# A change to a kernel

A Trainium2 kernel in raw Bass. Each change is traced through the code before it is run; then its result is given, and at the end why.

## The inputs

From the reference program:

~~~python
D_MODEL = 1024
BATCH = 1
SEQ = 256
DEPTH = 1
MEM_LEN = 256
EPS = 1e-6
NEG_INF = -1e30
BIG = 1e30
GLA_HEADS = 4
GLA_DK = 64
GLA_DV = 128
GLA_RANK = 16
GLA_TAU = 16.0
GLA_CHUNK = 64
NSA_HEADS = 8
NSA_KV_GROUPS = 2
NSA_HPG = NSA_HEADS // NSA_KV_GROUPS
NSA_DH = 64
CMP_BLOCK = 32
CMP_STRIDE = 16
CMP_HIDDEN = 128
SLC_BLOCK = 64
SLC_TOPK = 16
WINDOW = 512
Q_BLOCK = 128
REL_BUCKETS = 32
REL_MAX_DIST = 2048
XA_HEADS = 4
XA_DH = D_MODEL // XA_HEADS
PEER_HEADS = 8
PEER_NKEYS = 128
PEER_EXPERTS = PEER_NKEYS * PEER_NKEYS
PEER_TOPK = 16
PEER_DKEY = 128
PEER_TOKEN_CHUNK = 128
IN_SIZES = (GLA_HEADS * GLA_DK, GLA_HEADS * GLA_DK, GLA_HEADS * GLA_DV, GLA_HEADS * GLA_DV, GLA_RANK,
            NSA_HEADS * NSA_DH,
            NSA_KV_GROUPS * NSA_DH, NSA_KV_GROUPS * NSA_DH,
            NSA_KV_GROUPS * NSA_DH, NSA_KV_GROUPS * NSA_DH,
            NSA_KV_GROUPS * NSA_DH, NSA_KV_GROUPS * NSA_DH,
            NSA_HEADS * 3)
IN_COLS = sum(IN_SIZES)
def setup_inputs(seed=0):
    out = dict(first_inputs(seed))
    for name, value in second_inputs(seed + 1).items():
        if name != "x":
            out[name + "_2"] = value
    return out
def setup_inputs(seed=0):
    import zlib
    import numpy as np
    out = dict(_drawn_inputs(seed))
    spreads = {}
    factors = {'cmp_pos_k': 3.948,
     'norm_xattn': 5.137,
     'norm_mem': 4.408,
     'norm_mix_g_2': 4.223,
     'hgrn_lb_logits_2': 7.907,
     'hgrn_norm_g_2': 21.767,
     'hyena_conv_b_2': 27.736,
     'filt_b1_2': 7.199,
     'filt_freq1_2': 8.0,
     'filt_b2_2': 5.998,
     'filt_freq2_2': 27.942,
     'filt_decay_2': 4.368,
     'norm_ffn_g_2': 31.128,
     'norm_final_g_2': 22.975,
     'norm_ffn': 4.978}
    for name, (base, spread) in spreads.items():
        noise = np.random.default_rng([zlib.crc32(name.encode()), seed]).standard_normal(out[name].shape)
        drawn = base * np.exp(spread * noise) if base else spread * noise
        out[name] = jnp.asarray(drawn.astype(out[name].dtype))
    for name, factor in factors.items():
        out[name] = (out[name] * factor).astype(out[name].dtype)
    return out
~~~

## The kernel

This version passes the check below. Parts that the changes do not touch are left out, as marked.

~~~python
import itertools
from contextlib import ExitStack
from typing import NamedTuple
import concourse.bass as bass
from concourse import mybir
import numpy as np
T, D, P = 256, 1024, 128
NT, KD = T // P, D // P
EPS = 1e-6
NEG_INF = -1e30
GLA_H, GLA_DK, GLA_RANK = 4, 64, 16
GLA_TAU = 16.0
# ... lines 13 to 18 left out
PEER_H, NKEYS, TOPK = 8, 128, 16
HG_H = 8
# ... lines 21 to 24 left out
GROUP = 4
# ... lines 26 to 58 left out
    c["reset"] = np.tile((np.arange(T) % P != 0).astype(f), (P, 1))
# ... lines 60 to 79 left out
    def once(self):
        self.counter.sent += self.counter.by
        assert self.counter.sent == self.value, (self.counter.name, self.counter.sent, self.value)
        return self.counter.handle, self.counter.by
class Signal:
    def __init__(self, name, handle, by=1):
        self.name, self.handle, self.by, self.counted, self.sent = name, handle, by, 0, 0
    def next(self):
        self.counted += self.by
        return Mark(self, self.counted)
class Seq:
    def __init__(self, e):
        self.e, self.passed = e, {}
# ... lines 93 to 98 left out
    phases = 1
# ... lines 100 to 103 left out
    def scalar(self, q):
        pass
    def vector(self, q):
        pass
    def pool(self, q):
        pass
# ... lines 110 to 136 left out
def together(main, filler, every):
    for n, _ in enumerate(main):
        if n % every == 0:
            next(filler, None)
class Parts:
    def __init__(self, high, low, whole=None):
        self.high, self.low, self.marks, self.free = high, low, [None] * KD, None
        self.whole, self.whole_free = whole, None
# ... lines 145 to 149 left out
        self.nc, self.ctx, self.dram = nc, ctx, dram
# ... lines 151 to 161 left out
        self.whole = False
# ... lines 163 to 169 left out
    def mark(self, name):
        return self.sig(name).next()
    def sb(self, name, shape, ctx=None, dtype=F32):
        return (ctx or self.ctx).enter_context(self.nc.sbuf_tensor(name, shape, dtype))
    def bank(self, b, n=1):
        return self.psum[:, 512 * b:512 * (b + n)]
    def plan(self, step):
        self.steps.append(step)
        return step
# ... lines 179 to 181 left out
    def load(self, out, src, after=()):
# ... lines 183 to 200 left out
    def channels(self, src, acts, evac):
        self.submit(src, lambda unit: self.plan(Channels(self, unit, acts, evac)))
    def tokens(self, srcs, acts, cols, evac):
        whole = Tokens(self, acts, cols, srcs.shape[0], evac)
# ... lines 205 to 211 left out
    def __init__(self, c, out, src, after=()):
        slot = c.n_small % len(c.small_before)
        self.out, self.src, self.after = out, src, tuple(after) + tuple(c.fence) + (c.small_before[slot],)
# ... lines 215 to 227 left out
        self.unit.whole, self.unit.slot, self.unit.ready = self.ring, slot, c.landed[slot].next()
# ... lines 229 to 237 left out
        u.part, u.whole = part, None
# ... lines 239 to 243 left out
        u.ready = c.mark("weights_low_by_" + self.low_by)
# ... lines 245 to 248 left out
    def scalar(self, q):
        q.wait_ge(self.landed, self.part_free)
        q.e.activation(self.high, self.ring, ACT.Copy).then_inc(*self.rounded.once())
# ... lines 252 to 280 left out
        self.marks = list(acts.marks)
        self.done = c.mark("multiplied")
# ... lines 283 to 301 left out
    def scalar(self, q):
        self.evac.scalar(q, self.out, self.done)
    def vector(self, q):
        self.evac.vector(q, self.out, self.done)
    def pool(self, q):
        self.evac.pool(q, self.out, self.done)
class LateChannels(Channels):
    phases = 2
# ... lines 310 to 312 left out
    def scalar(self, q):
        yield
        self.evac.scalar(q, self.out, self.done)
    def vector(self, q):
        yield
        self.evac.vector(q, self.out, self.done)
    def pool(self, q):
        yield
        self.evac.pool(q, self.out, self.done)
def late_channels(c, srcs, acts, evac, make_norm, beside=()):
# ... lines 323 to 337 left out
    def __init__(self, c, acts, cols, n_units, evac):
        self.acts, self.cols, self.n_units, self.n_k, self.evac = acts, cols, n_units, KD // n_units, evac
class TokenUnit(Step):
    def __init__(self, c, whole, unit, n):
        self.whole, self.unit, self.n = whole, unit, n
# ... lines 343 to 346 left out
        self.marks = list(whole.acts.marks)
        self.done = c.mark("multiplied")
# ... lines 349 to 361 left out
        whole, w, acts = self.whole, self.weights, self.whole.acts
# ... lines 363 to 377 left out
    def scalar(self, q):
        if self.final:
            for i in range(NT):
                self.evacs[i].scalar(q, self.whole.out[i], self.done)
class Evac:
    def scalar(self, q, out, done):
        pass
    def vector(self, q, out, done):
        pass
    def pool(self, q, out, done):
        pass
class Keep(Evac):
    def __init__(self, dst, func=ACT.Copy, scale=1.0, after=()):
        self.dst, self.func, self.scale, self.after = dst, func, scale, after
    def out_of_psum(self, c):
        self.kept = c.mark("kept")
        c.last_kept = self.kept
        return self.kept
    def scalar(self, q, out, done):
        q.wait_ge(done, *self.after)
        q.e.activation(self.dst, out, self.func, bias=0.0, scale=self.scale).then_inc(*self.kept.once())
class Late(Evac):
    def __init__(self, dst, scale, c):
        self.dst, self.scale, self.c = dst, scale, c
    def out_of_psum(self, c):
        self.scaled = c.last_kept = c.mark("late_scaled")
        return self.scaled
    def vector(self, q, out, done):
        q.wait_ge(done)
        q.e.scalar_tensor_tensor(out=self.dst, in0=out, scalar=self.scale, in1=self.c.rms, op0=ALU.mult,
                                 op1=ALU.mult).then_inc(*self.scaled.once())
class AddToH(Evac):
    def __init__(self, c, h, n, squares):
        self.h, self.n, self.c, self.squares = h[:, n, :], n, c, squares
    def out_of_psum(self, c):
# ... lines 413 to 415 left out
    def vector(self, q, out, done):
        q.wait_ge(done)
        q.e.tensor_tensor(self.h, self.h, out, ALU.add).then_inc(*self.added.once())
    def pool(self, q, out, done):
        self.square.pool(q)
class Square(Step):
    def __init__(self, c, squares, k, x, after):
        self.out, self.x, self.after = squares.work[:, k, :], x, after
        self.extra = squares.free
        self.squared = squares.marks[k] = c.mark("squared")
    def pool(self, q):
        q.wait_ge(*self.after, *self.extra)
        q.e.tensor_tensor(self.out, self.x, self.x, ALU.mult).then_inc(*self.squared.once())
class Squares:
    def __init__(self, work, free=()):
        self.work, self.marks, self.free = work, [None] * KD, tuple(free)
# ... lines 432 to 440 left out
        last = q.e.matmul(self.out, self.ones, self.squares, start=self.k == 0, stop=self.k == KD - 1)
# ... lines 442 to 446 left out
        self.mean, self.root, self.ready = c.mark("mean_square"), c.mark("root"), c.mark("rstd")
# ... lines 448 to 455 left out
    def scalar(self, q):
        q.wait_ge(self.mean)
        q.e.activation(self.tmp, self.tmp, ACT.Sqrt).then_inc(*self.root.once())
class SquareGained(Step):
    def __init__(self, c, out, k, x, gain, after):
        self.out, self.x, self.gain, self.after = out[:, k, :], x, gain[:, k:k + 1], tuple(after)
        self.squared = c.mark("head_squared")
    def scalar(self, q):
        q.wait_ge(*self.after)
        q.e.activation(self.out, self.x, ACT.Square, bias=0.0, scale=self.gain).then_inc(*self.squared.once())
# ... lines 466 to 474 left out
        last = q.e.matmul(self.out, self.ones, self.squares, start=self.k == 0, stop=self.k == KD - 1)
# ... lines 476 to 479 left out
        self.c, self.tmp, self.both = c, tmp, both
        self.summed = [c.summed, c.summed_gained]
        self.mean, self.root, self.ready = c.mark("mean_square"), c.mark("root"), c.mark("rstd")
# ... lines 483 to 500 left out
    def __init__(self, c, x, gain, tmp, k):
        self.x, self.gain, self.tmp = x[:, k, :], gain[:, k:k + 1], tmp
    def vector(self, q):
        q.e.scalar_tensor_tensor(out=self.x, in0=self.x, scalar=self.gain, in1=self.tmp, op0=ALU.mult, op1=ALU.mult)
class NormalizeChunk(Step):
    def __init__(self, c, x, gain, out, tmp, parts, k):
        self.x, self.gain, self.out, self.tmp = x[:, k, :], gain[:, k:k + 1], out[:, k, :], tmp
        self.high, self.low, self.parts_free = parts.high[:, k, :], parts.low[:, k, :], parts.free
        self.normed, self.rounded, self.ready = c.mark("normed"), c.mark("acts_high"), c.mark("acts_low")
        parts.marks[k] = self.ready
# ... lines 511 to 515 left out
    def scalar(self, q):
        q.wait_ge(self.parts_free, self.normed)
        q.e.activation(self.high, self.out, ACT.Copy).then_inc(*self.rounded.once())
class GainedActs(Step):
    def __init__(self, c, x, gain, parts, k, after=()):
        self.x, self.gain, self.high, self.low = x, gain[:, k:k + 1], parts.high[:, k, :], parts.low[:, k, :]
        self.after, self.parts_free = tuple(after), parts.free
        self.rounded, self.ready = c.mark("acts_high"), c.mark("acts_low")
        parts.marks[k] = self.ready
    def scalar(self, q):
        q.wait_ge(self.parts_free, *self.after)
        q.e.activation(self.high, self.x, ACT.Identity, bias=0.0, scale=self.gain).then_inc(*self.rounded.once())
# ... lines 528 to 532 left out
    def __init__(self, c, x, gain, out, tmp, parts=None, after=()):
        self.x, self.gain, self.out, self.tmp, self.parts, self.after = x, gain, out, tmp, parts, tuple(after)
# ... lines 535 to 568 left out
    def __init__(self, c, x, parts, k, after=()):
        self.x, self.high, self.low, self.after = x, parts.high[:, k, :], parts.low[:, k, :], tuple(after)
        self.parts_free = parts.free
        self.rounded, self.ready = c.mark("acts_high"), c.mark("acts_low")
        parts.marks[k] = self.ready
    def scalar(self, q):
        q.wait_ge(self.parts_free, *self.after)
        q.e.activation(self.high, self.x, ACT.Copy).then_inc(*self.rounded.once())
    def vector(self, q):
        q.wait_ge(self.rounded)
        q.e.tensor_tensor(self.low, self.x, self.high.bitcast(F32), ALU.subtract).then_inc(*self.ready.once())
class Barrier(Step):
    def __init__(self, c):
        self.drained = {role: c.mark(role + "_drained") for role in ("tensor", "scalar", "vector", "pool")}
        c.fence = tuple(self.drained.values())
# ... lines 584 to 586 left out
    def scalar(self, q):
        q.e.drain().then_inc(*self.drained["scalar"].once())
        q.wait_ge(*self.drained.values())
    def vector(self, q):
        q.e.drain().then_inc(*self.drained["vector"].once())
        q.wait_ge(*self.drained.values())
    def pool(self, q):
        q.e.drain().then_inc(*self.drained["pool"].once())
        q.wait_ge(*self.drained.values())
def settle(c, q, role, ins):
    m = c.mark(role + "_settled")
    ins.then_inc(*m.once())
    q.wait_ge(m)
# ... lines 600 to 604 left out
    def __init__(self, c, xn, xr):
        self.xn, self.xr, self.marks = xn, xr, list(xn.marks)
        self.turned = xr.marks = [c.mark("reversed") for _ in range(KD)]
# ... lines 608 to 612 left out
class GateInputs(Step):
    phases = 3
    def __init__(self, c, whole, normed, small_w, small_came, glr, gates, w2, w2_came, gate):
        self.c, self.whole, self.small_w, self.glr, self.gates = c, whole, small_w, glr, gates
# ... lines 617 to 627 left out
        c, whole = self.c, self.whole
# ... lines 629 to 662 left out
    def __init__(self, c, gate, za, z_kept):
        self.c, self.gate, self.za, self.z_kept = c, gate, za, z_kept
        self.logged, self.ready = c.mark("gla_gate_log"), c.mark("gla_gate_ready")
# ... lines 666 to 676 left out
    def __init__(self, c, at, b, gate, ready):
        self.c, self.at, self.b, self.gate, self.ready, self.reset = c, at, b, gate, ready, c.reset[:, :]
        self.cleared, self.scanned = c.mark("gla_scores_cleared"), c.mark("gla_scanned")
    def pool(self, q):
        q.e.memset(self.at, 0.0).then_inc(*self.cleared.once())
# ... lines 682 to 686 left out
class GlaLevel(Step):
# ... lines 688 to 690 left out
        self.phases = 5 if m else 2
# ... lines 692 to 700 left out
    def vector(self, q):
        c, g, m = self.c, self.g, self.m
        if m:
            eu = g.e[:, self.u, :, :]
            bb, ee = halves(g.b[:, :, :], m), halves(eu, m)
# ... lines 706 to 757 left out
class HeadNorm(Step):
    phases = 5
    def __init__(self, c, o, hd, b, sq, tmp, tmp_free, gain, gated, ready):
        self.c, self.b, self.gain, self.ready = c, b, gain, tuple(ready)
# ... lines 762 to 781 left out
    def vector(self, q):
# ... lines 783 to 785 left out
        q.e.tensor_scalar(self.tmp, self.c.bank(self.b)[:, 0:T], 1.0 / P, EPS, ALU.mult, ALU.add).then_inc(
# ... lines 787 to 795 left out
class GlaHead(Step):
    phases = 6
# ... lines 798 to 800 left out
        self.mixed, self.taken = c.mark("gla_mixed"), c.mark("gla_taken")
# ... lines 802 to 805 left out
    def tensor(self, q):
# ... lines 807 to 811 left out
        q.e.matmul(c.bank(u)[:, P:T], vh[:, 1, :], g.at[:, r, j, 1, :], start=False, stop=True).then_inc(
# ... lines 813 to 820 left out
    def vector(self, q):
        yield
        yield from self.norm.vector(q)
class Gla:
    pass
def gla(c, ctx, q, k, gate, gate_ready, projected, v, values, gr, out_gain, o, finish_gates):
    g = Gla()
    g.q, g.k, g.v, g.projected, g.values = q, k, v, projected, values
# ... lines 829 to 832 left out
    g.at = c.sb("gla_scores", [P, 2, 2, NT, P], ctx)
    g.across = c.sb("gla_scores_across", [P, 2, 2, P], ctx)
    start = c.plan(GlaStart(c, g.at[:, :, :, :, :], g.b, gate, gate_ready))
    g.cleared, g.scanned = start.cleared, start.scanned
    g.operands_free, g.kept = [(), ()], None
    yield from pipeline(c, [lambda u, n=n, m=m: GlaLevel(c, g, n, m, u) for n, m in enumerate([P] + LEVELS + [0])], 2)
# ... lines 839 to 841 left out
    gated_ready = finish_gates()
    yield from pipeline(c, [lambda u, h=h: GlaHead(c, g, h, u, sq, tmp, tmp_free, out_gain, gr, o, gated_ready)
                            for h in range(GLA_H)], GLA_H)
class SwapGroups(Step):
    def __init__(self, c, kv, projected):
        self.c, self.kv, self.after = c, kv, list(projected)
# ... lines 848 to 858 left out
        self.after = [swap.swapped, pos_came] + list(swap.after)
        self.ready = c.mark("cmp_blocks")
# ... lines 861 to 874 left out
        self.c, self.raw, self.n, self.last, self.blocks, self.col = c, raw, n, n == n_units - 1, blocks, col
        self.ready, self.b, self.bank_free = ready, b, bank_free
# ... lines 877 to 892 left out
        self.ready = c.mark("cmp_hidden")
# ... lines 894 to 898 left out
def compress(c, s, kv, projected):
    srcs = [c.dram["cmp_k_w1"], c.dram["cmp_v_w1"]]
    after = list(projected) + [s.swap_came]
# ... lines 902 to 917 left out
    keys = c.plan(CompressedKeys(c, s.w2, s.w2_came, s.hid[:, 0, :, :], s.hid[:, 1, :, :], [hidden], s.k_cmp[:, :],
# ... lines 919 to 941 left out
class CompressedKeys(Step):
# ... lines 943 to 950 left out
    def tensor(self, q):
# ... lines 952 to 956 left out
        last.then_inc(*self.keys.once())
# ... lines 958 to 964 left out
    def vector(self, q):
        c, early = self.c, P // CMP_STRIDE - 1
        q.wait_ge(self.keys)
# ... lines 968 to 971 left out
class BranchGates(Step):
    def __init__(self, c, sig, gates, gates_kept, cmp_coef):
        self.c, self.sig, self.gates, self.gates_kept, self.cmp_coef = c, sig, gates, gates_kept, cmp_coef
        self.sigmoid, self.ready = c.mark("nsa_gate_sigmoid"), c.mark("nsa_gate_ready")
    def scalar(self, q):
        q.wait_ge(self.gates_kept)
        q.e.activation(self.sig[:, :, :], self.gates, ACT.Sigmoid).then_inc(*self.sigmoid.once())
# ... lines 979 to 983 left out
class Attend(Step):
    phases = 6
# ... lines 986 to 1007 left out
    def tensor(self, q):
        c, s, i, n, b0 = self.c, self.s, self.i, self.n, self.b0
        q_i = slice(P * i, P * i + P)
        q.wait_ge(*s.projected, *self.bank_free)
# ... lines 1012 to 1018 left out
        else:
            rows = slice(64 * self.g, 64 * self.g + 64)
            keys = s.kv[("ks", "kw")[self.branch]]
# ... lines 1022 to 1040 left out
    def vector(self, q):
# ... lines 1042 to 1066 left out
        q.wait_ge(s.gates_ready)
# ... lines 1068 to 1096 left out
class NsaOutputs(Step):
    phases = 5
# ... lines 1099 to 1158 left out
def nsa(c, ctx, s, q, kv, vt, o, projected, values, room):
# ... lines 1160 to 1168 left out
    first, second = chains
# ... lines 1170 to 1174 left out
def first_mixer(c, h, xn, work, tmp, mem_kv, spare):
    with ExitStack() as ctx:
# ... lines 1177 to 1193 left out
        gates = c.sb("nsa_gates", [P, NT, 24], ctx)
# ... lines 1195 to 1197 left out
        with ExitStack() as inner:
# ... lines 1199 to 1218 left out
            projected = [c.last_kept]
# ... lines 1220 to 1268 left out
        filler = projections()
# ... lines 1270 to 1315 left out
class AttendMemory(Step):
    phases = 6
# ... lines 1318 to 1329 left out
    def tensor(self, q):
        c, x, b = self.c, self.x, self.b
        tile = slice(P * self.i, P * self.i + P)
        q.wait_ge(*x.projected, *self.bank_free)
# ... lines 1334 to 1389 left out
    def scalar(self, q):
        self.split.scalar(q)
    def vector(self, q):
        self.split.vector(q)
# ... lines 1394 to 1421 left out
class Route(Step):
    phases = 3
# ... lines 1424 to 1460 left out
    def scalar(self, q):
# ... lines 1462 to 1472 left out
        q.e.activation(self.gates, self.gates, ACT.Exp).then_inc(*self.powers.once())
# ... lines 1474 to 1489 left out
    def vector(self, q):
        c, r = self.c, self.r
        heads = range(PEER_H)
# ... lines 1493 to 1513 left out
        q.e.tensor_tensor(self.gates, r.top, over(r.top[:, :, 0], TOPK, 2), ALU.subtract).then_inc(
# ... lines 1515 to 1519 left out
        q.e.tensor_tensor(self.res[:, 2, :, :], self.gates, over(self.zs, TOPK, 2), ALU.mult).then_inc(
# ... lines 1521 to 1528 left out
class Routing:
    def __init__(self, c, area, half_dim, q, sk, queries, pairs, gates_high, gates_low):
        self.half_dim, self.q, self.sk, self.queries, self.pairs = half_dim, q, sk, list(queries), pairs
        self.gates_high, self.gates_low = gates_high, gates_low
        at = [0]
# ... lines 1534 to 1558 left out
class Onehots(Step):
    phases = 2
# ... lines 1561 to 1598 left out
class ApplyGates(Step):
    def __init__(self, c, x, g, spread):
        self.c, self.x, self.g, self.spread, self.there = c, x, g, spread.spread, x.there
        gates = c.bank(spread.b, 2).rearrange("p (t a n) -> p a n t", t=GROUP, a=2)
# ... lines 1603 to 1611 left out
    def scalar(self, q):
        q.wait_ge(self.spread, self.copy_free)
        q.e.activation(self.copy, self.high, ACT.Copy).then_inc(*self.copied.once())
    def vector(self, q):
        there, copy = self.there, self.copy
        tokens = slice(GROUP * self.g, GROUP * self.g + GROUP)
        dst, kept = self.x.experts[:, 0:there, tokens], self.x.experts[:, there:NKEYS, tokens]
        q.wait_ge(self.copied)
        q.e.tensor_tensor(self.high[:, 0:there, :], copy[:, 0:there, :], self.low[:, 0:there, :],
                          ALU.add).then_inc(*self.added.once())
        q.e.tensor_tensor(kept, copy[:, there:NKEYS, :], self.low[:, there:NKEYS, :],
                          ALU.add).then_inc(*self.stored.once())
        q.wait_ge(self.added)
        q.e.tensor_tensor(dst, dst, self.high[:, 0:there, :], ALU.mult).then_inc(*self.applied.once())
class Hidden(Evac):
    def __init__(self, x, n, after):
        self.x, self.n, self.after = x, n, after
    def out_of_psum(self, c):
# ... lines 1630 to 1645 left out
    def vector(self, q, out, done):
        if self.gated:
            dst = self.x.experts[:, self.n, 0:self.gated]
            q.wait_ge(self.kept, self.stored)
            q.e.tensor_tensor(dst, out[:, 0:self.gated], dst, ALU.mult).then_inc(*self.multiplied.once())
# ... lines 1651 to 1656 left out
    def scalar(self, q):
        q.wait_ge(*self.gated, *self.coef_free)
        q.e.activation(self.high, self.src, ACT.Copy).then_inc(*self.rounded.once())
    def vector(self, q):
        q.wait_ge(self.rounded)
        q.e.tensor_tensor(self.low, self.src, self.high.bitcast(F32), ALU.subtract).then_inc(*self.ready.once())
# ... lines 1663 to 1706 left out
    def vector(self, q):
        self.evac.vector(q, self.c.bank(self.b)[:, 0:T], self.turned)
    def pool(self, q):
        self.evac.pool(q, None, None)
class Experts:
    pass
def peer(c, h, xn, work, tmp, gained, squares, name, gain, half_dim, wq, subkeys, down, up, following=()):
    n_q = 2 * PEER_H * half_dim // P
    with ExitStack() as ctx:
# ... lines 1716 to 1742 left out
        with ExitStack() as inner:
# ... lines 1744 to 1746 left out
            n_groups, used, finished, first = T // GROUP, 0, 0, 43
# ... lines 1748 to 1802 left out
class LowerBound(Step):
    def __init__(self, c, lbl, lb, one_minus, t2):
        self.c, self.lbl, self.lb, self.one_minus, self.t2 = c, lbl, lb, one_minus, t2
        self.shifted, self.powers, self.ready = c.mark("hg_lb_shifted"), c.mark("hg_lb_powers"), c.mark("hg_lb_ready")
    def vector(self, q):
        c, lb, one_minus, t2 = self.c, self.lb, self.one_minus, self.t2
        settle(c, q, "vector", q.e.tensor_tensor(lb, self.lbl[:, 0, :], self.lbl[:, 1, :], ALU.max))
        q.e.tensor_tensor(t2, self.lbl, over(lb, 2, 1), ALU.subtract).then_inc(*self.shifted.once())
        q.wait_ge(self.powers)
        settle(c, q, "vector", q.e.tensor_tensor(one_minus, t2[:, 0, :], t2[:, 1, :], ALU.add))
        settle(c, q, "vector", q.e.reciprocal(one_minus, one_minus))
        settle(c, q, "vector", q.e.tensor_tensor(lb, t2[:, 0, :], one_minus, ALU.mult))
        q.e.tensor_scalar(one_minus, lb, -1.0, 1.0, ALU.mult, ALU.add).then_inc(*self.ready.once())
# ... lines 1816 to 1854 stand in the diff
        self.at, self.after, self.cleared = at, after, c.mark("hg_scores_cleared")
    def pool(self, q):
        q.wait_ge(self.after)
        q.e.memset(self.at, 0.0).then_inc(*self.cleared.once())
class HgrnLevel(Step):
# ... lines 1860 to 1875 left out
    def vector(self, q):
        c, s, m = self.c, self.s, self.m
        if m:
# ... lines 1879 to 1881 left out
            q.wait_ge(s.scanned, *self.operands_free)
# ... lines 1883 to 1893 left out
            q.wait_ge(self.q_decayed, *s.projected)
# ... lines 1895 to 1901 left out
        else:
            q.wait_ge(*self.operands_free)
            q.e.tensor_tensor(self.kl[:, :, :], s.kf[:, :, :], s.kb[:, :, :], ALU.add).then_inc(
                *self.k_scaled.once())
            yield
        for part in range(2):
            yield
            heads = slice(4 * part, 4 * part + 4)
            b0 = 2 * self.u
            area = c.bank(b0, 2).rearrange("p (h i t) -> p h i t", h=4, i=NT)
            q.wait_ge(self.scored[part], s.cleared, self.kept_before[part])
# ... lines 1913 to 1927 left out
    def tensor(self, q):
# ... lines 1929 to 1935 left out
        else:
            yield
            q.wait_ge(*self.s.projected)
# ... lines 1939 to 1949 left out
class HgrnHead(Step):
# ... lines 1951 to 1957 left out
    def tensor(self, q):
        s, hd, out = self.s, self.hd, self.c.bank(self.b)
        v0, v1 = self.v[:, 0, P * hd:P * hd + P], self.v[:, 1, P * hd:P * hd + P]
        q.wait_ge(*self.after, *self.bank_free)
        q.e.matmul(out[:, 0:P], v0, s.at[:, hd, 0, :], start=True, stop=False)
        q.e.matmul(out[:, 0:P], v1, s.bwd[:, hd, :], start=False, stop=True)
        q.e.matmul(out[:, P:T], v0, s.fwd[:, hd, :], start=True, stop=False)
        q.e.matmul(out[:, P:T], v1, s.at[:, hd, 1, :], start=False, stop=True).then_inc(*self.mixed.once())
    def scalar(self, q):
        q.wait_ge(self.mixed, self.o_free)
# ... lines 1968 to 1997 stand in the diff
    for hd in range(HG_H):
        c.hg_taken = c.plan(HgrnHead(c, s, hd, v, o, o_free)).taken
        yield
class Activate(Step):
    def __init__(self, c, x, func, after):
        self.x, self.func, self.after, self.ready = x, func, after, c.mark("activated")
    def scalar(self, q):
        q.wait_ge(self.after)
        q.e.activation(self.x, self.x, self.func).then_inc(*self.ready.once())
class FilterLayer(Step):
    phases = 2
# ... lines 2009 to 2019 left out
    def vector(self, q):
# ... lines 2021 to 2023 left out
        q.e.tensor_scalar(hid, c.bank(self.b)[0:FILT_H, 0:T], self.bias, self.freq, ALU.add, ALU.mult).then_inc(
# ... lines 2025 to 2039 left out
    def __init__(self, c, decay, came):
        self.decay, self.came, self.ready = decay, came, c.mark("filt_decay")
    def scalar(self, q):
        q.wait_ge(*self.came)
        q.e.activation(self.decay, self.decay, ACT.Abs).then_inc(*self.ready.once())
class FilterTile(Step):
    phases = 3
# ... lines 2047 to 2067 left out
    def vector(self, q):
        f, i, both = self.f, self.i, self.both
# ... lines 2070 to 2077 left out
        q.e.tensor_tensor(both[:, i, 1, :], f.window[:, 0:D], f.window[:, D:2 * D], ALU.subtract).then_inc(
# ... lines 2079 to 2114 left out
class Transform(Step):
# ... lines 2116 to 2125 left out
    def tensor(self, q):
# ... lines 2127 to 2130 left out
        last.then_inc(*self.transformed.once())
    def scalar(self, q):
        q.wait_ge(self.transformed)
        q.e.activation(self.dst, self.c.bank(self.b), ACT.Copy).then_inc(*self.kept.once())
class TurnU(Step):
# ... lines 2136 to 2145 left out
            last = q.e.transpose(self.c.bank(self.b)[:, P * i:P * i + P], self.u[:, P * i:P * i + P], self.c.ident[:, :])
        last.then_inc(*self.turned.once())
    def scalar(self, q):
        q.wait_ge(self.turned)
# ... lines 2150 to 2175 stand in the diff
        self.u, self.x0 = u[:, n, :], x0[:, n, :]
        self.b = c.take_bank()
        self.bank_free = c.bank_free[self.b]
        self.mixed, self.taken, self.gated = c.mark("hy_mixed"), c.mark("hy_taken"), c.mark("hy_gated")
# ... lines 2180 to 2187 left out
    def vector(self, q):
# ... lines 2189 to 2192 left out
        q.e.scalar_tensor_tensor(out=self.u, in0=c.bank(self.b)[:, 0:T], scalar=1.0 / T, in1=self.u, op0=ALU.mult,
                                 op1=ALU.add).then_inc(*self.taken.once())
# ... lines 2195 to 2197 left out
    def scalar(self, q):
        self.split.scalar(q)
class ShortConv(Evac):
    def __init__(self, c, n, dst, into=None, lent=None):
        self.c, self.n, self.dst, self.into, self.lent = c, n, dst, into, lent
    def out_of_psum(self, c):
# ... lines 2204 to 2215 left out
    def vector(self, q, out, done):
        c, n, dst = self.c, self.n, self.dst
# ... lines 2218 to 2222 left out
        q.e.scalar_tensor_tensor(out=dst[:, 0:T - 1], in0=out[:, 1:T], scalar=conv_w[:, 2, n:n + 1],
                                 in1=dst[:, 0:T - 1], op0=ALU.mult, op1=ALU.add).then_inc(*self.taken.once())
        if self.into is not None:
            q.wait_ge(self.taken)
            q.e.tensor_tensor(self.into, self.into, dst, ALU.mult).then_inc(*self.made.once())
class Gated(Evac):
    def __init__(self, dst, gate, ready):
        self.dst, self.gate, self.ready = dst, gate, ready
    def out_of_psum(self, c):
        self.taken = c.last_gated = c.mark("branch_taken")
        return self.taken
    def vector(self, q, out, done):
        q.wait_ge(done, self.ready)
        q.e.tensor_tensor(self.dst, out, self.gate, ALU.mult).then_inc(*self.taken.once())
class Merge(Evac):
    def __init__(self, ya, gate):
        self.ya, self.gate = ya, gate
    def out_of_psum(self, c):
# ... lines 2241 to 2243 left out
    def vector(self, q, out, done):
# ... lines 2245 to 2247 left out
        q.e.tensor_tensor(self.ya, self.ya, self.gate, ALU.add).then_inc(*self.merged.once())
def second_mixer(c, h, xn, work, gained, make_norm, following):
    w = c.dram["w_in_2"]
    with ExitStack() as ctx:
        x0 = c.sb("hy_x0", [P, KD, T], ctx)
        u = c.sb("hy_u", [P, KD, T], ctx)
        og = c.sb("hg_og", [P, KD, T], ctx)
        sga = c.sb("gate_a", [P, KD, T], ctx)
        sgb = c.sb("gate_b", [P, KD, T], ctx)
        o = work
        with ExitStack() as inner:
            q = c.sb("hg_q", [P, HG_H, T], inner)
            zf = c.sb("hg_zf", [P, HG_H, T], inner)
# ... lines 2261 to 2272 stand in the diff
                    yield
                c.flush(c.dram["w_in_2_v"][0][0], c.dram["w_in_2_v"][0][1])
                s.projected = [c.plan(Activate(c, q[:, :, :], ACT.Silu, c.last_kept)).ready]
                yield
                for half in range(2):
                    cols = slice(512 * half, 512 * half + 512)
                    yield from c.tokens(c.dram["w_in_2_v"][half], xn, 512, lambda i, cols=cols: Keep(v[:, i, cols]))
# ... lines 2280 to 2293 stand in the diff
                    pass
                c.whole = False
# ... lines 2296 to 2306 stand in the diff
            tmps = c.sb("hg_tmp", [P, 2, T], inner)
            x = c.sb("hy_x", [P, T], inner)
            lent = []
            def convolved():
                for n in range(KD):
                    c.channels(w[32 + n], xn, ShortConv(c, n, x0[:, n, :]))
                    yield
                    c.channels(w[40 + n], xn, ShortConv(c, 8 + n, u[:, n, :]))
                    yield
                    c.channels(w[48 + n], xn, ShortConv(c, 16 + n, x[:, :], u[:, n, :], lent))
                    yield
            filler = convolved()
            heads, tmps_free = [], [(), ()]
            def head(b, hd):
# ... lines 2321 to 2326 stand in the diff
                pass
            c.low_by = "vector"
            c.flush(c.dram["w_branch_a_2"][0], c.dram["w_branch_a_2"][1])
# ... lines 2330 to 2337 left out
        ut = c.sb("hy_ut", [P, NT, D], ctx)
        fu = c.sb("hy_fu", [P, NT, 2, D], ctx)
        fk = c.sb("hy_fk", [P, NT, 2, D], ctx)
        for k in range(KD):
            c.plan(SplitActs(c, o[:, k, :], xn, k, heads))
        def branch_a():
            for n in range(KD):
                c.channels(c.dram["w_branch_a_2"][n], xn, Gated(ya[:, n, :], sga[:, n, :], gates_ready))
                yield
        filler = branch_a()
        for n in range(KD):
            turned_u = c.plan(TurnU(c, u, ut, n, [u_ready])).kept
        for j in range(NT):
            for a in range(2):
# ... lines 2352 to 2369 stand in the diff
            c.plan(Hyena(c, y, basis, u, x0, xn, n, [spectrum.ready], [branch_a_done]))
        for n in range(KD):
            c.channels(c.dram["w_branch_b_2"][n], xn, Merge(ya[:, n, :], sgb[:, n, :]))
# ... lines 2373 to 2376 left out
        gained = Parts(*(c.sb(f"acts_spare_2_{x}", [P, KD, T], ctx, F32R) for x in ("high", "low")))
        squares = to_h(c, c.dram["w_out_2"], xn, h, work, gained, c.gain("norm_ffn_g_2"), following)
    return gained, squares
class Came(Step):
    def __init__(self, c, marks, filled=()):
        self.marks, self.filled = list(marks), list(filled)
    def tensor(self, q):
        q.wait_ge(*self.marks, *self.filled)
    def scalar(self, q):
        q.wait_ge(*self.marks)
    def vector(self, q):
        q.wait_ge(*self.marks)
    def pool(self, q):
        q.wait_ge(*self.marks)
class FillOnes(Step):
    def __init__(self, c):
        self.c, self.filled = c, c.mark("ones_filled")
    def vector(self, q):
        q.e.memset(self.c.ones[:, :], 1.0).then_inc(*self.filled.once())
class Gains(Step):
    def __init__(self, c, out, a, b):
        self.out, self.a, self.b = out, a, b
    def vector(self, q):
        q.e.tensor_tensor(self.out, self.a, self.b, ALU.mult)
class Finish(Step):
    def __init__(self, stored):
        self.stored = stored
    def sync(self, q):
        q.wait_ge(self.stored)
def program(nc, dram, out):
    with ExitStack() as ctx:
# ... lines 2408 to 2423 left out
        c.masks = c.sb("masks", [P, 2 * len(LEVELS), P])
        c.reset = c.sb("reset", [P, T])
        both = c.sb("both", [P, T])
# ... lines 2427 to 2432 stand in the diff
            mem_kv = (c.sb("mem_k", [P, KD, T], shared), c.sb("mem_v", [P, NT, D], shared))
            squares = first_mixer(c, h, xn, work, tmp, mem_kv, spare)
            squares = cross_attention(c, h, xn, work, tmp, mem_kv, spare, squares,
# ... lines 2436 to 2438 left out
        with ExitStack() as between:
            gained = Parts(*(c.sb(f"acts_gained_{x}", [P, KD, T], between, F32R) for x in ("high", "low")))
# ... lines 2441 to 2562 left out
~~~

## The check

Each version is built for the chip and then run in the instruction-level simulator with its race detector on. The run must end, and the outputs must be finite and agree with the reference within bounds. A version can fail by a data race, a semaphore race, a deadlock, NaN or inf, wrong values, a read of memory that it has not written, or a refusal by the build. The simulator fills memory that was never written with NaN and refuses most reads of bytes that still belong to an earlier tile.

## Change 1, to the kernel above

~~~diff
--- before.py
+++ after.py
@@ -1816,39 +1816,42 @@
     def scalar(self, q):
         q.wait_ge(self.shifted)
         q.e.activation(self.t2, self.t2, ACT.Exp).then_inc(*self.powers.once())
-class HgrnKeys(Step):
-    phases = 2
-    def __init__(self, c, z, k, lb, one_minus, projected, ready):
-        self.z, self.k, self.lb, self.one_minus, self.after = z, k, lb, one_minus, [projected]
-        self.bound_ready = ready
-        self.sigmoids, self.bounded, self.logged = c.mark("hg_sigmoids"), c.mark("hg_bounded"), c.mark("hg_logged")
-        self.c, self.scaled = c, c.mark("hg_scaled")
-    def scalar(self, q):
-        q.wait_ge(*self.after)
+class HgrnKeys(Evac):
+    def __init__(self, c, z, k, lb, one_minus, bound_ready):
+        self.c, self.z, self.k, self.lb, self.one_minus, self.bound_ready = c, z, k, lb, one_minus, bound_ready
+    def out_of_psum(self, c):
+        self.late = Late(self.z, 1.0, c)
+        taken = self.late.out_of_psum(c)
+        self.sigmoids, self.scaled = c.mark("hg_sigmoids"), c.mark("hg_scaled")
+        self.bounded = c.last_bounded = c.mark("hg_bounded")
+        return taken
+    def vector(self, q, out, done):
+        self.late.vector(q, out, done)
+    def scalar(self, q, out, done):
+        q.wait_ge(self.late.scaled)
         q.e.activation(self.k, self.z, ACT.Sigmoid, scale=-1.0)
         q.e.activation(self.z, self.z, ACT.Sigmoid).then_inc(*self.sigmoids.once())
-        yield
+    def pool(self, q, out, done):
+        q.wait_ge(self.sigmoids, self.bound_ready)
+        q.e.tensor_scalar(self.z, self.z, self.one_minus, self.lb, ALU.mult, ALU.add).then_inc(*self.scaled.once())
+        q.e.tensor_scalar(self.k, self.k, self.one_minus, None, ALU.mult)
+        q.wait_ge(self.scaled)
+        q.e.tensor_scalar(self.z, self.z, 2.0 ** -62, None, ALU.max).then_inc(*self.bounded.once())
+class HgrnLogs(Step):
+    def __init__(self, c, z, bounded):
+        self.z, self.bounded, self.logged = z, bounded, c.mark("hg_logged")
+    def scalar(self, q):
         q.wait_ge(self.bounded)
         q.e.activation(self.z, self.z, ACT.Ln).then_inc(*self.logged.once())
-    def vector(self, q):
-        k, z = self.k, self.z
-        q.wait_ge(self.bound_ready, self.sigmoids)
-        for hd in range(HG_H):
-            q.e.tensor_scalar(k[:, hd, :], k[:, hd, :], self.one_minus[:, hd:hd + 1], None, ALU.mult)
-            last = q.e.tensor_scalar(z[:, hd, :], z[:, hd, :], self.one_minus[:, hd:hd + 1], self.lb[:, hd:hd + 1],
-                                     ALU.mult, ALU.add)
-        last.then_inc(*self.scaled.once())
-        q.wait_ge(self.scaled)
-        q.e.tensor_scalar(z, z, 2.0 ** -62, None, ALU.max).then_inc(*self.bounded.once())
 class HgrnScan(Step):
-    def __init__(self, c, zf, zb, bf, bb, heads, logged):
-        self.c, self.zf, self.zb, self.bf, self.bb, self.heads, self.logged = c, zf, zb, bf, bb, heads, logged
+    def __init__(self, c, z, b, heads, back, logged):
+        self.c, self.z, self.b, self.heads, self.back, self.logged = c, z, b, heads, back, logged
         self.reset, self.scanned = c.reset[:, :], c.mark("hg_scanned")
     def vector(self, q):
         q.wait_ge(self.logged)
         for hd in self.heads:
-            q.e.tensor_tensor_scan(self.bf[:, hd, :], self.reset, self.zf[:, hd, :], 0.0, ALU.mult, ALU.add)
-            last = q.e.tensor_tensor_scan(self.bb[:, hd, ::-1], self.reset, self.zb[:, hd, ::-1], 0.0, ALU.mult, ALU.add)
+            b, z = (x[:, hd, ::-1] if self.back else x[:, hd, :] for x in (self.b, self.z))
+            last = q.e.tensor_tensor_scan(b, self.reset, z, 0.0, ALU.mult, ALU.add)
         last.then_inc(*self.scanned.once())
 class HgrnClear(Step):
     def __init__(self, c, at, after):
@@ -1968,30 +1971,20 @@
         q.e.activation(self.o[:, self.hd, :], self.c.bank(self.b)[:, 0:T], ACT.Copy).then_inc(*self.taken.once())
 class Hgrn:
     pass
-def hgrn(c, ctx, s, q, zf, zb, projected, v, o, finish):
-    lb = c.sb("hg_lb", [P, KD], ctx)
-    one_minus = c.sb("hg_one_minus", [P, KD], ctx)
-    t2 = c.sb("hg_t2", [P, 2, KD], ctx)
-    lbl = c.gain("lb").rearrange("p (l k) -> p l k", l=2)
-    ready = c.plan(LowerBound(c, lbl, lb[:, :], one_minus[:, :], t2[:, :, :])).ready
-    s.q = q
-    s.kf = c.sb("hg_kf", [P, HG_H, T], ctx)
-    s.kb = c.sb("hg_kb", [P, HG_H, T], ctx)
-    both = [HgrnKeys(c, z[:, :, :], k[:, :, :], lb, one_minus, projected, ready) for z, k in ((zf, s.kf), (zb, s.kb))]
-    for _ in range(HgrnKeys.phases):
-        for keys in both:
-            c.plan(keys)
-            yield
+def hgrn(c, ctx, s, q, zf, zb, bounded, v, o, finish):
+    logged = [c.plan(HgrnLogs(c, z[:, :, :], mark)).logged for z, mark in ((zf, bounded[0]), (zb, bounded[1]))]
     s.bf = c.sb("hg_bf", [P, HG_H, T], ctx)
     s.bb = c.sb("hg_bb", [P, HG_H, T], ctx)
-    for hd in range(0, HG_H, 2):
-        s.scanned = c.plan(HgrnScan(c, zf, zb, s.bf, s.bb, (hd, hd + 1), keys.logged)).scanned
-        yield
+    yield
+    for back, (z, b) in enumerate(((zf, s.bf), (zb, s.bb))):
+        for hd in range(0, HG_H, 4):
+            s.scanned = c.plan(HgrnScan(c, z, b, range(hd, hd + 4), back, logged[back])).scanned
+            yield
     s.places = [(zf, zb), (c.sb("hg_q2", [P, HG_H, T], ctx), c.sb("hg_k2", [P, HG_H, T], ctx))]
     s.at = c.sb("hg_scores", [P, HG_H, NT, P], ctx)
     s.fwd = c.sb("hg_scores_fwd", [P, HG_H, P], ctx)
     s.bwd = c.sb("hg_scores_bwd", [P, HG_H, P], ctx)
-    s.cleared = c.plan(HgrnClear(c, s.at[:, :, :, :], projected)).cleared
+    s.cleared = c.plan(HgrnClear(c, s.at[:, :, :, :], bounded[1])).cleared
     s.operands_free, s.kept = [(), ()], [None, None]
     yield from pipeline(c, [lambda u, n=n, m=m: HgrnLevel(c, s, n, m, u) for n, m in enumerate([P] + LEVELS + [0])], 2)
     o_free = finish()
@@ -2150,26 +2143,24 @@
         q.e.activation(self.dst, self.c.bank(self.b)[:, 0:T].rearrange("p (i c) -> p i c", i=NT), ACT.Copy).then_inc(
             *self.kept.once())
 class Spectrum(Step):
-    def __init__(self, c, fu, fk, y, ut, j, ready):
+    def __init__(self, c, fu, fk, y, o, j, ready):
         self.c, self.after, self.y = c, list(ready), [y[:, j, a, :] for a in range(2)]
         self.uc, self.us, self.kc, self.ks = fu[:, j, 0, :], fu[:, j, 1, :], fk[:, j, 0, :], fk[:, j, 1, :]
-        self.t1, self.t2 = ut[:, 0, :], ut[:, 1, :]
-        self.product, self.real = [c.mark("spectrum_product") for _ in range(2)], c.mark("spectrum_real")
+        self.t1, self.t2 = (o[:, k:k + 4, :].rearrange("p k t -> p (k t)") for k in (0, 4))
+        self.product, self.real = c.mark("spectrum_product"), c.mark("spectrum_real")
         self.ready = c.mark("spectrum_ready")
     def pool(self, q):
         q.wait_ge(*self.after)
-        q.e.tensor_tensor(self.t2, self.us, self.ks, ALU.mult).then_inc(*self.product[0].once())
-        q.wait_ge(self.real)
-        q.e.tensor_tensor(self.t2, self.us, self.kc, ALU.mult).then_inc(*self.product[1].once())
+        q.e.tensor_tensor(self.t2, self.us, self.ks, ALU.mult).then_inc(*self.product.once())
     def vector(self, q):
         q.wait_ge(*self.after)
-        settle(self.c, q, "vector", q.e.tensor_tensor(self.t1, self.uc, self.kc, ALU.mult))
-        q.wait_ge(self.product[0])
+        q.e.tensor_tensor(self.t1, self.uc, self.kc, ALU.mult)
+        q.e.tensor_tensor(self.y[1], self.uc, self.ks, ALU.mult)
+        q.wait_ge(self.product)
         q.e.tensor_tensor(self.y[0], self.t1, self.t2, ALU.subtract).then_inc(*self.real.once())
         q.wait_ge(self.real)
-        settle(self.c, q, "vector", q.e.tensor_tensor(self.t1, self.uc, self.ks, ALU.mult))
-        q.wait_ge(self.product[1])
-        q.e.tensor_tensor(self.y[1], self.t1, self.t2, ALU.add).then_inc(*self.ready.once())
+        settle(self.c, q, "vector", q.e.tensor_tensor(self.t1, self.us, self.kc, ALU.mult))
+        q.e.tensor_tensor(self.y[1], self.y[1], self.t1, ALU.add).then_inc(*self.ready.once())
 class Hyena(Step):
     def __init__(self, c, y, basis, u, x0, xn, n, ready, parts_after):
         self.c, self.y, self.basis, self.n, self.after = c, y, basis, n, list(ready)
@@ -2261,12 +2252,21 @@
             zb = c.sb("hg_zb", [P, HG_H, T], inner)
             v = c.sb("hg_v", [P, NT, D], inner)
             z = [zf[:, n, :] for n in range(KD)] + [zb[:, n, :] for n in range(KD)]
-            late_channels(c, [w[8 + n] for n in range(2 * KD)], gained, lambda n: Late(z[n], 1.0, c), make_norm)
+            s = Hgrn()
+            s.q = q
+            s.kf = c.sb("hg_kf", [P, HG_H, T], inner)
+            s.kb = c.sb("hg_kb", [P, HG_H, T], inner)
+            k = [s.kf[:, n, :] for n in range(KD)] + [s.kb[:, n, :] for n in range(KD)]
+            keys = []
+            def make_keys(n):
+                hd = n % KD
+                keys.append(HgrnKeys(c, z[n], k[n], c.lb[:, hd:hd + 1], c.one_minus[:, hd:hd + 1], c.bound_ready))
+                return keys[-1]
+            late_channels(c, [w[8 + n] for n in range(2 * KD)], gained, make_keys, make_norm)
             c.whole = True
             c.flush(w[0], w[1])
-            projected = c.last_kept
+            bounded = [keys[KD - 1].bounded, keys[2 * KD - 1].bounded]
             c.rotation = [4, 5, 6]
-            s = Hgrn()
             def more():
                 for n in range(KD):
                     c.channels(w[n], xn, Keep(q[:, n, :]))
@@ -2280,14 +2280,24 @@
                 c.flush(w[24], w[25])
                 s.values = [c.last_kept]
                 yield
-                for first, dst in ((24, og), (56, sga), (64, sgb)):
-                    for n in range(KD):
-                        c.channels(w[first + n], xn, Keep(dst[:, n, :]))
-                        yield
+                for n in range(KD):
+                    c.channels(w[24 + n], xn, Keep(og[:, n, :]))
+                    yield
+                for n in range(KD):
+                    c.channels(w[56 + n], xn, Keep(sga[:, n, :]))
+                    yield
+                for n in range(KD):
+                    c.channels(w[64 + n], xn, Keep(sgb[:, n, :], ACT.Sigmoid))
+                    if n == 2:
+                        gates.append(c.plan(Activate(c, og[:, :, :], ACT.Silu, c.last_kept)).ready)
+                    if n == 3:
+                        gates.append(c.plan(Activate(c, sga[:, :, :], ACT.Sigmoid, c.last_kept)).ready)
+                    yield
             def in_turns(units):
                 for n, _ in enumerate(units):
-                    c.whole = n % 2 == 0
+                    c.whole = n < 14 or n % 2 == 0
                     yield
+            gates = []
             filler = in_turns(more())
             def finish():
                 for _ in filler:
@@ -2296,11 +2306,11 @@
                 c.low_by = "pool"
                 c.flush(w[32], w[40])
                 return xn.whole_free
-            together(hgrn(c, inner, s, q, zf, zb, projected, v, o, finish), filler, 1)
+            for n, _ in enumerate(hgrn(c, inner, s, q, zf, zb, bounded, v, o, finish)):
+                for _ in range(4 if n == 0 else 2 if 4 < n < 9 else 1):
+                    next(filler, None)
+            gated_ready, gates_ready = gates
             c.barrier()
-        gated_ready = c.plan(Activate(c, og[:, :, :], ACT.Silu, c.last_kept)).ready
-        for x in (sga, sgb):
-            gates_ready = c.plan(Activate(c, x[:, :, :], ACT.Sigmoid, c.last_kept)).ready
         both = c.sb("filters", [P, NT, 2, D], ctx)
         with ExitStack() as inner:
             sq = c.sb("hg_sq", [P, HG_H, T], inner)
@@ -2321,6 +2331,9 @@
                 norm = HeadNorm(c, o, hd, b, sq, tmps, tmps_free, c.gain("hgrn_norm_g_2"), og, [c.hg_taken, gated_ready])
                 heads.append(norm.normed)
                 return norm
+            next(filler)
+            next(filler)
+            next(filler)
             together(pipeline(c, [lambda b, hd=hd: head(b, hd) for hd in range(HG_H)], 2), filler, 2)
             together(filters(c, inner, both), filler, 1)
             for _ in filler:
@@ -2352,18 +2365,19 @@
                 for half in range(2):
                     c.plan(Transform(c, fk, [both[:, i, a, :] for i in range(NT)], basis, came, j, a, half,
                                      [c.filters_made]))
-                    next(filler, None)
         y = both
+        next(filler)
+        next(filler)
+        transformed = [c.transform_kept]
         for j in range(NT):
             for a in range(2):
                 for half in range(2):
                     c.plan(Transform(c, fu, [ut[:, i, :] for i in range(NT)], basis, came, j, a, half, [turned_u]))
-        transformed = [c.transform_kept]
+            spectrum = c.plan(Spectrum(c, fu, fk, y, o, j, transformed + [c.transform_kept] + xn.marks))
+            transformed.append(spectrum.ready)
+            next(filler)
         for _ in filler:
             pass
-        for j in range(NT):
-            spectrum = c.plan(Spectrum(c, fu, fk, y, ut, j, transformed))
-            transformed = transformed + [spectrum.ready]
         c.flush(c.dram["w_branch_b_2"][0], c.dram["w_branch_b_2"][1])
         branch_a_done = xn.free
         for n in range(KD):
@@ -2427,6 +2441,9 @@
         gg = c.sb("gain_product", [P, KD])
         came += [c.load(c.masks[:, :, :], dram["masks"]), c.load(c.reset[:, :], dram["reset"])]
         c.plan(Came(c, came, [c.plan(FillOnes(c)).filled]))
+        c.lb, c.one_minus, at = (c.sb(n, [P, KD * w]) for n, w in (("hg_lb", 1), ("hg_one_minus", 1), ("hg_t", 2)))
+        c.bound_ready = c.plan(LowerBound(c, c.gain("lb").rearrange("p (l k) -> p l k", l=2), c.lb[:, :],
+                                          c.one_minus[:, :], at[:, :].rearrange("p (l k) -> p l k", l=2))).ready
         c.plan(Gains(c, gg[:, :], c.gain("norm_final"), c.gain("norm_mix_g_2")))
         with ExitStack() as shared:
             spare = Parts(*(c.sb(f"acts_spare_{x}", [P, KD, T], shared, F32R) for x in ("high", "low")))
~~~

### Trace

1. The hunks, in order.
 - `HgrnKeys` becomes an `Evac` working on vector, scalar and pool per 256-column chunk. It writes z and k and uses marks `late_scaled`, `hg_sigmoids`, `hg_scaled`, `hg_bounded`.
 - `HgrnLogs` takes over the Ln.
 - `HgrnScan` handles one direction and four heads.
 - `hgrn` drops its bound and key buffers, and `HgrnClear` waits `bounded[1]`.
 - `Spectrum` keeps t1 and t2 in `o` instead of `ut`, computes `y[1]` in place, and has one `product` mark.
 - `second_mixer` allocates kf and kb earlier, and evacuates sgb through Sigmoid.
 - The og and sga `Activate` steps move into the filler, and the filler pacing and `c.whole` pattern change.
 - Three `next(filler)` calls go before the head norms.
 - The fk/fu/Spectrum/branch-a order changes.
 - `program` plans `LowerBound` at the start, with three small persistent tensors.

2. `LowerBound`: is `lb` loaded when it runs? The step is planned after `Came`, whose vector and scalar roles wait `*self.marks`. The loads in `came` before that are left out, though the adjacent `Gains` reads `c.gain(...)` at the same point. Vector sends `shifted`, scalar waits it and sends `powers`, vector waits that. No cycle. The shapes are [P,8], [P,8], and [P,16] viewed as [P,2,8], so growth is 128 bytes per partition in the outer context. The total cannot be formed.

3. `HgrnKeys`, n=0. Vector: `q.wait_ge(done)`, z[0] = PSUM*rms, inc `late_scaled`. Scalar waits `self.late.scaled`, writes k[0] from z[0], then z[0] in place, inc `sigmoids`. Pool waits `sigmoids` and `bound_ready`, and its operands are all SBUF, so the PSUM ban on GpSimd is respected. z is scaled with inc `hg_scaled`; k is scaled; `q.wait_ge(self.scaled)`; then max with inc `hg_bounded`. The scalars are `c.lb[:, hd:hd+1]` with hd = n % 8, so n=9 uses column 1, matching zb head 1. Last, n=15: zb[7], kb[7], column 7.

4. Does `bounded` cover k? The k operation stands before the max in the Pool queue and has no mark. The queue is FIFO, and each Q7 core works only on its own 16 partitions. The max's completion needs all cores, each of which passed its k share earlier. `bounded[0]` is keys[7] and `bounded[1]` is keys[15], so earlier chunks are covered too. Marks are made in `out_of_psum` and sent in second-phase order, as `late_scaled` is. `late_channels` itself is left out.

5. Can the new scalar waits in `LateChannels` deadlock? Scalar waits vector's `late_scaled`, vector waits the matmul, and Pool waits scalar. All are second-phase actions after the first phase's matmul. `c.rms` is read by vector without its own wait, so the norm is already emitted earlier. No later-planned producer appears in this chain.

6. `HgrnLogs` waits bounded[0] and bounded[1], then does Ln in place over all of z. The scans run back=0 heads 0-3, 4-7 on zf, then back=1 likewise on zb reversed. Each waits `logged[back]`. `s.scanned` is the fourth mark, and in vector order it covers all. The levels wait `s.scanned` before reusing zf and zb.

7. Filler pacing: is q's Silu planned soon enough? Four nexts follow the first yield and one follows each of the four scans, so eight q channels are submitted before level 0 is planned. Two nexts then follow its first slot, and the first of them plans `Activate(q)`. That is no later than before, when one next followed.

8. Gates. At sgb n=2, og's channels are eleven or more submissions old. At n=3, sga's last is four submissions older. The submit lookahead is left out, but the two-source `c.flush(w, w)` calls fit a short one. Both Activates stand on scalar behind the Keeps. sgb is written by `Keep(..., ACT.Sigmoid)`, and `finish` drains the filler before `c.barrier()`, which orders sgb's later reader. `gates` receives exactly two marks.

9. kf and kb are written earlier. Their first write waits `late.scaled`, which needs a matmul over all eight chunks of the gained input, so the preceding stage is upstream. The `c.whole` change only picks more units of a kind already mixed in, and `finish` still returns `xn.whole_free`. The three added `next(filler)` calls submit x0[0], u[0] and x[0], matching the flushed w[32], w[40].

10. Spectrum buffers. t1 is `o[:, 0:4, :]` and t2 is `o[:, 4:8, :]`, 4*256 = 1024 wide, equal to D. Are o's readers finished? `SplitActs` reads o on scalar (`rounded`) and on vector (`ready`), and `xn.marks` holds all eight `ready` marks. These are in `after`, so that closes. y is `both`, read only by the fk transforms; `transformed = [c.transform_kept]` taken after them covers it. For j=0 the newest `transform_kept` covers fu[:,0]; for j=1 it covers fu[:,1], and `spectrum.ready` of j=0 guards t2 against Pool's next write.

11. Spectrum on vector, j=0:
 `q.e.tensor_tensor(self.t1, self.uc, self.kc, ALU.mult)`: no increment.
 `q.e.tensor_tensor(self.y[1], self.uc, self.ks, ALU.mult)`: no increment.
 `q.wait_ge(self.product)`: met by Pool's t2 operation alone.
 `q.e.tensor_tensor(self.y[0], self.t1, self.t2, ALU.subtract)`: reads t1.
 What tells vector that t1 has landed? The removed line was `settle(...)` on t1, which incremented and waited. Now neither write of the first pair signals, and Pool's product depends only on `after`, so it may already be met. Nothing but queue position orders t1's write before its read.

12. Does queue position suffice? The Trainium skill's VectorE page says the DRAIN does not make a same-engine read-after-write safe, and that a semaphore or one intervening DVE operation removed the stale reads measured. So the y[1] operation probably hides the fault in silicon timing, but it is no synchronization edge. The kernel's own `ApplyGates` has an intervening `stored` operation and still does `q.wait_ge(self.added)` before reading `high`. The new Pool code likewise waits `scaled` across the k operation. A detector working from semaphores has no edge for t1.

13. The rest of Spectrum: `real` is sent by y[0] and waited, which covers the earlier y[1] write and the t1 read. The second t1 is settled, and then y[1] is added in place. Formula: real = uc*kc - us*ks, imaginary = uc*ks + us*kc, unchanged. The arithmetic stands.

14. Branch-a filler: two nexts, then one per j, making four of eight; the `for` drains the rest before the flush. Later `to_h` writes to work follow vector's additions, which stand behind the Spectrum.

15. Weighing: numbers, deadlock and space raise no finding on the printed lines. The one open place is t1 in `Spectrum.vector`, written and read on VectorE with no completion mark between, for both j. The doubt is whether the detector accepts one intervening instruction as order. The forecast is a data race on t1.

Verdict before the run: it fails with a data race (chance of passing: 36 in 100).

### Result

The version failed with a data race.

~~~text
RaceCondition: Single-core race (core 0)
READ(work) without proper synchronization with prior op WRITE(work) which is DVE instruction #1719, but this READ is only synchronized with DVE instructions through #1718.
Prior Instruction I-9877 : DVE TensorTensor wait:S[acts_low]>=80 out=[dt.float32@work_set:[[2048, 128], [1, 1024]]] in=[dt.float32@hy_fu_set:[[4096, 128], [1, 1024]], dt.float32@hy_fk_set:[[4096, 128], [1, 1024]]] op=AluOpType.mult 
Current Instruction I-9880 : DVE TensorTensor wait:S[spectrum_product]>=1 out=[dt.float32@filters_set:[[4096, 128], [1, 1024]]] in=[dt.float32@work_set:[[2048, 128], [1, 1024]], dt.float32@work_set+1024:[[2048, 128], [1, 1024]]] op=AluOpType.subtract  update:S[spectrum_real]++1
~~~

## Trying a fix

Step 11 found this fault. I-9877, DVE #1719, is the first `t1` product into `work`; I-9880 is the `y[0]` subtraction, reading it and waiting only `spectrum_product`. Order reaches #1718. Settling the intervening `y[1]` product supplies the missing completion and keeps the pair unseparated.

~~~diff
--- before.py
+++ after.py
@@ -2156,5 +2156,5 @@
         q.wait_ge(*self.after)
         q.e.tensor_tensor(self.t1, self.uc, self.kc, ALU.mult)
-        q.e.tensor_tensor(self.y[1], self.uc, self.ks, ALU.mult)
+        settle(self.c, q, "vector", q.e.tensor_tensor(self.y[1], self.uc, self.ks, ALU.mult))
         q.wait_ge(self.product)
         q.e.tensor_tensor(self.y[0], self.t1, self.t2, ALU.subtract).then_inc(*self.real.once())
~~~

The wait on the later `y[1]` instruction also covers the `t1` product before it in the vector queue, for both `j`. `settle` draws and sends its mark at once, so the count stays in step; Pool's product does not depend on it, so no cycle arises. No memory is added. The second `t1` is already settled and `real` guards its reuse. The remaining risk is a fault in `Hyena` or after, which the stop could have hidden. Chance of passing: 87 in 100.

The patched version passed the check.

The pass confirms that completion of the `self.y[1]` product covers the `self.t1` write for both `j`; the patched version was not run on a chip. The patch cures the fault for the check and keeps the change whole. No other place to mend shows. The change's other hunks ran only together, so none is proven alone.

## Why change 1 failed

The deciding rule is the one that the checker applies, borne out by the message and the pass: queue position is no completion. A later instruction's completion on the strict FIFO VectorE queue does cover an earlier write. Before change 1, `settle` on the first product gave that completion. The VectorE page reports that one intervening DVE operation removed the stale reads it measured, and a 1024-element product intervenes here.

On a chip. Only the checker objects to this; by the code and the pages no harm to the result on a chip follows (not run).

The trace in hindsight. The forecast was right. Steps 11 and 12 decided it and hold: step 11 asked what tells vector that `t1` has landed, and step 12 weighed the intervening operation against both the VectorE page and the kernel's own `ApplyGates`.

Recounts agree: 8 + 8 + 16 columns of 4 bytes are 128 bytes; 4 + 4 nexts bring eight q channels; 4 × 256 = 1024.

The result settles the doubt in step 15: the detector does not accept one intervening instruction as order. The pass of the patched version supports the outcome of steps 2 to 10, 13 and 14 in the simulator. Steps 2, 4, 5, 8, 9 and 14 leaned partly on left-out lines: the loads, `late_channels`, the submit lookahead, the earlier stage and `to_h`.

To carry over. When a settle between a write and a read on VectorE is dropped, even with an independent instruction between them, check that some completion at or after that write is still waited on before the read. A wait that only another engine's increment meets does not order it, unless that increment itself comes after a wait on such a completion.
